# A change to a kernel

A Trainium2 kernel in raw Bass. Each change is traced through the code before it is run; then its result is given, and at the end why.

## The inputs

From the reference program:

~~~python
D_MODEL = 1024
BATCH = 1
SEQ = 128
DEPTH = 2
DEC_BATCH = 1
DEC_SEQ = 256
PAST_LEN = 128
GRID_W = 64
HEAD_DIM = 64
MIX_WIDTH = D_MODEL
GROUP_WIDTH = MIX_WIDTH // 4
ATTN_HEADS = GROUP_WIDTH // HEAD_DIM
ATTN_KV_HEADS = ATTN_HEADS // 2
ATTN_GROUP = ATTN_HEADS // ATTN_KV_HEADS
NA_HEADS = GROUP_WIDTH // HEAD_DIM
NA_KH = 8
NA_KW = 16
FOURIER_HEADS = 4
FOURIER_HEAD_W = GROUP_WIDTH // FOURIER_HEADS
POOL_WINDOWS = (2, 4, 8, 16)
POOL_GROUP_W = GROUP_WIDTH // len(POOL_WINDOWS)
Q_BLOCK = 128
ROPE_THETA = 10000.0
ATTN_SCALE = HEAD_DIM ** -0.5
PEER_HEADS = 8
PEER_N_KEYS = 128
PEER_N_EXPERTS = PEER_N_KEYS * PEER_N_KEYS
PEER_KEY_DIM = 256
PEER_TOPK = 16
PEER_CHUNK = 128
ALPHA = (2 * DEPTH) ** 0.25
BETA = (8 * DEPTH) ** -0.25
LN_EPS = 1e-6
RMS_EPS = 1e-6
ADA_CHUNKS = 6
A_Q_W = ATTN_HEADS * HEAD_DIM
A_KV_W = ATTN_KV_HEADS * HEAD_DIM
IN_SPLITS = (A_Q_W, A_KV_W, A_KV_W, GROUP_WIDTH, GROUP_WIDTH, GROUP_WIDTH, GROUP_WIDTH, GROUP_WIDTH)
~~~

The reference program's inputs, by name, type and shape:

~~~text
x_prompt: float32 [1, 128, 1024]
x_sample: float32 [1, 256, 1024]
cache_attn_k: float32 [1, 2, 128, 2, 64]
cache_attn_v: float32 [1, 2, 128, 2, 64]
cache_na_k: float32 [1, 2, 128, 4, 64]
cache_na_v: float32 [1, 2, 128, 4, 64]
c: float32 [1, 1024]
c_ctx: float32 [1024]
w_ada: float32 [2, 1024, 6144]
b_ada: float32 [2, 6144]
w_in: float32 [2, 1024, 1792]
q_norm_g: float32 [2, 64]
k_norm_g: float32 [2, 64]
w_fourier: float32 [2, 256, 256]
na_bias: float32 [2, 4, 15, 31]
w_pool: float32 [2, 4, 64, 64]
pool_scale: float32 [2, 256]
w_out: float32 [2, 1024, 1024]
ln1_g: float32 [2, 1024]
ln1_b: float32 [2, 1024]
ln2_g: float32 [2, 1024]
ln2_b: float32 [2, 1024]
peer_wq: float32 [2, 1024, 2048]
peer_k1: float32 [2, 128, 128]
peer_k2: float32 [2, 128, 128]
peer_u: float32 [2, 16384, 1024]
peer_v: float32 [2, 16384, 1024]
~~~

## The kernel

This version passes the check below. Parts that the changes do not touch are left out, as marked.

~~~python
from contextlib import ExitStack
import concourse.bass as bass
from concourse import mybir
F32 = mybir.dt.float32
U32 = mybir.dt.uint32
ALU = mybir.AluOpType
ACT = mybir.ActivationFunctionType
AX_X = mybir.AxisListType.X
P = 128
D = 1024
KC = D // P
DEPTH = 2
HD = 64
GRID_W = 64
NA_KH = 8
NA_KW = 16
NB = 3
T = NB * P
BLOCKS = list(range(NB))
KEYS = T + P
HEADS = 8
TOPK = 16
PICKS = HEADS * TOPK
N_KEYS = 128
EXPERTS = N_KEYS * N_KEYS
ALPHA = (2 * DEPTH) ** 0.25
EPS = 1e-6
WT = 256
RING = 3
SLOTS = 4
GROUP = 4
BODY = 4
LOW = -3.0e38
ADA_T, IN_T, OUT_T, Q_T = 24, 7, 4, 8
PICKS_IT = BODY * GROUP
ITS = PICKS // PICKS_IT
EARLY = 2
TAIL = 3
# ... lines 39 to 41 left out
T_AQ, T_AKV, T_FX, T_NQ, T_NK, T_NV, T_PX = range(7)
JOBS = [(b, m, h) for b in range(NB) for m in range(2) for h in range(4)]
KEY_LO = [0, P, P]
KEY_HI = [P, KEYS, KEYS]
TURNS = 2 + NB + 1 + NB + 2 * NB + 2
INS = 5 * NB + 4
def cols_at(l):
    return ADA_T // RING + (1 + ADA_T) * l
def in_at(l, j, b):
    before = sum(2 if i in (T_NQ, T_NK) else NB for i in range(j))
    return INS * l + before + b + 1
def stream(b):
    return 0 if b == 0 else 1
class Steps:
    def __init__(self, eng):
        self.eng, self.taken, self.given = eng, {}, {}
    def take(self, sem, n=1, unit=1):
        k = self.taken[sem.name] = self.taken.get(sem.name, 0) + n
        self.eng.wait_ge(sem, k * unit)
    def free(self, sem, depth):
        k = self.taken[sem.name] = self.taken.get(sem.name, 0) + 1
        if k > depth:
            self.eng.wait_ge(sem, k - depth)
    def give(self, ins, sem):
        self.given[sem.name] = self.given.get(sem.name, 0) + 1
        ins.then_inc(sem, 1)
    def step(self, ins, sem):
        self.give(ins, sem)
        self.eng.wait_ge(sem, self.given[sem.name])
def program(nc, ins, outs):
    with ExitStack() as ctx:
        def sb(name, shape, dt=F32):
            return ctx.enter_context(nc.sbuf_tensor(name, shape, dt))
        def sem(name):
            return ctx.enter_context(nc.semaphore(name))
        ps = ctx.enter_context(nc.psum_tensor("ps", [P, 8, 512], F32))
        ps_turn = ps[:, 0:2, :].rearrange("p a n -> p (a n)")
        ps_proj = [ps[:, 2 + i, :] for i in range(2)]
        ps_sc = [ps[:, 4 + i, :] for i in range(2)]
        ps_pt = ps[:, 6, :]
        ps_o = ps[:, 7, :]
# ... lines 83 to 86 left out
        hT = sb("hT", [P, KC, T])
# ... lines 88 to 91 left out
        mixT = sb("mixT", [P, KC, T])
# ... lines 93 to 136 left out
        def part(shape):
            n = 1
            for s in shape:
                n *= s
            v = room[:, at[0]:at[0] + n]
            at[0] += n
            assert at[0] <= 2 * SLOTS * D
            return v
# ... lines 145 to 151 left out
        probT = part([2, 3 * P]).rearrange("p (s n) -> p s n", s=2)
# ... lines 153 to 170 left out
        def small(shape, dt=F32):
            n = 1
            for s in shape:
                n *= s
            v = mix_flat[:, at[0]:at[0] + n]
            at[0] += n
            assert at[0] <= KC * T
            return v if dt == F32 else v.bitcast(dt)
        scr = small([NB * 2, N_KEYS]).rearrange("p (i n) -> p i n", i=NB * 2)
        cand = small([TOPK, TOPK])
# ... lines 181 to 193 left out
        dots = sb("dots", [P, GROUP])
        gelu = sb("gelu", [P, GROUP])
        weight = sb("weight", [P, GROUP])
        diag = sb("diag", [P, SLOTS, P])
        w_landed = [sem(f"w_landed{i}") for i in range(RING)]
        w_free = sem("w_free")
        ada_tile_in = sem("ada_tile_in")
        row_done = sem("row_done")
        row_copied = sem("row_copied")
        col_done = sem("col_done")
        col_free = sem("col_free")
        consts_in = sem("consts_in")
        tables_in = sem("tables_in")
        small_in = [sem(f"small_in{l}") for l in range(DEPTH)]
        small_used = sem("small_used")
        ln1_in = sem("ln1_in")
        ln2_in = sem("ln2_in")
        ln1_used = sem("ln1_used")
        ln2_used = sem("ln2_used")
        pool_ready = sem("pool_ready")
        turn_ready = sem("turn_ready")
        turn_free = sem("turn_free")
        proj_ready = sem("proj_ready")
        proj_free = sem("proj_free")
        ada_ready = sem("ada_ready")
# ... lines 219 to 223 left out
        std_ready = sem("std_ready")
        xhat_ready = sem("xhat_ready")
        hT_ready = sem("hT_ready")
        h2_ready = sem("h2_ready")
        in_ready = sem("in_ready")
# ... lines 229 to 236 left out
        mix_side_ready = sem("mix_side_ready")
# ... lines 238 to 243 left out
        probT_ready = sem("probT_ready")
        o_ready = sem("o_ready")
        o_free = sem("o_free")
        mo_ready = sem("mo_ready")
        mo_free = sem("mo_free")
# ... lines 249 to 260 left out
        gelu_ready = sem("gelu_ready")
        weight_ready = sem("weight_ready")
        diag_ready = sem("diag_ready")
        y_cleared = sem("y_cleared")
        y_free = sem("y_free")
        x_ready = sem("x_ready")
        out_done = sem("out_done")
        w_view = [w.rearrange("l (k p) n -> l p k n", p=P)
                  for w in (ins["w_ada"], ins["w_in"], ins["w_out"], ins["peer_wq"])]
        table_u = ins["peer_u"].rearrange("l e d -> (l e) d")
        table_v = ins["peer_v"].rearrange("l e d -> (l e) d")
        block = ctx.enter_context(nc.Block())
        def load_small(eng, l):
            def load(dst, src, s):
                eng.dma_start(dst, src).then_inc(s, 16)
            load(b_row[0:6 * KC, :], ins["b_ada"][l].rearrange("(k p) -> k p", p=P), small_in[l])
            load(cache_k[:, 0:P], ins["cache_attn_k"][0, l].rearrange("t h d -> t (h d)"), small_in[l])
            load(cache_k[:, P:3 * P], ins["cache_na_k"][0, l].rearrange("t h d -> t (h d)"), small_in[l])
            load(av[:, 3, :], ins["cache_attn_v"][0, l].rearrange("t h d -> t (h d)"), small_in[l])
            load(nv[:, 3, :], ins["cache_na_v"][0, l].rearrange("t h d -> t (h d)"), small_in[l])
            for h in range(6):
                g = ins["q_norm_g" if h < 4 else "k_norm_g"][l:l + 1, :]
                load(qk_g[:, h, :], g.to_broadcast([P, HD]), small_in[l])
            load(wf[:], ins["w_fourier"][l].rearrange("(c p) n -> p c n", p=P), small_in[l])
            for g in range(4):
                load(wp[64 * (g % 2):64 * (g % 2) + 64, g // 2, :], ins["w_pool"][l, g], small_in[l])
            load(b_row[6 * KC:6 * KC + 2, :], ins["pool_scale"][l].rearrange("(c p) -> c p", p=P), small_in[l])
            load(k12[:, 0, :], ins["peer_k1"][l], small_in[l])
            load(k12[:, 1, :], ins["peer_k2"][l], small_in[l])
            for r in range(4):
                for h in range(4):
                    load(na_b[64 * (r % 2):64 * (r % 2) + 64, r // 2, h, 0:2 * P].rearrange("p (a b) -> p a b", a=4),
                         ins["na_bias_slid"][l, h, :, NA_KH - 1 - r:NA_KH + 3 - r, :], small_in[l])
        @block.sync
        def _(sp):
            sp.sem_inc(w_free, RING)
            with sp.Fori(0, ADA_T // RING) as i:
                for s in range(RING):
                    sp.wait_ge(w_free, i * RING + s + 1)
                    sp.dma_start(ring[:, s], w_view[0][0][:, :, bass.ds((i * RING + s) * WT, WT)]).then_inc(w_landed[s], 16)
            n = ADA_T
            def map_tile(l, i):
                if isinstance(i, int) and i == 0:
                    sp.wait_ge(mo_ready, (l + 1) * NB * OUT_T)
                sp.wait_ge(row_done, ADA_T * (l + 1) + i)
                cols_ = bass.ds(i * WT, WT) if not isinstance(i, int) else slice(i * WT, (i + 1) * WT)
                sp.dma_start(ada_tile[:], w_view[0][l + 1][:, :, cols_]).then_inc(ada_tile_in, 16)
            for l in range(DEPTH):
                maps = 0
                for w, tiles in zip(w_view[1:], (IN_T, OUT_T, Q_T)):
                    for j in range(tiles):
                        if tiles == OUT_T and j == RING:
                            if l > 0:
                                sp.wait_ge(row_done, ADA_T * (l + 1))
                            sp.dma_start(ada_tile[:], w[l][:, :, j * WT:(j + 1) * WT]).then_inc(ada_tile_in, 16)
                            continue
                        if tiles == Q_T and j >= EARLY + RING and l + 1 < DEPTH:
                            map_tile(l, maps)
                            maps += 1
                        sp.wait_ge(w_free, n + 1)
                        sp.dma_start(ring[:, n % RING], w[l][:, :, j * WT:(j + 1) * WT]).then_inc(w_landed[n % RING], 16)
                        n += 1
                if l + 1 < DEPTH:
# ... lines 324 to 328 left out
        def _(pool):
# ... lines 330 to 335 left out
            for t, name in ((dftL, "const_dft_latent"), (dftP, "const_dft_prompt"), (dftC, "const_dft_channel"),
                            (poolL, "const_pool_latent"), (poolP, "const_pool_prompt"), (rope, "const_rope"),
                            (na_mask, "const_na_mask")):
                pool.dma_start(t[:], ins[name]).then_inc(tables_in, 16)
            pool.wait_ge(tables_in, 16 * 7)
            pool.sem_inc(u_free, SLOTS)
            pool.sem_inc(v_free, SLOTS)
            for l in range(DEPTH):
# ... lines 344 to 350 left out
                for b in range(NB):
                    step = l * NB + b
                    def copy_cur(base, g):
                        ins_ = nc.gpsimd.tensor_copy(cur[:, g % BODY, :], idx[:, step % 2, bass.ds(base * BODY * GROUP + g * GROUP, GROUP)]
                                                     if not isinstance(base, int) else
                                                     idx[:, step % 2, (base * BODY + g) * GROUP:(base * BODY + g + 1) * GROUP])
                        ins_.then_inc(cur_ready, 1)
                        pool.wait_ge(cur_ready, step * (PICKS // GROUP) + base * BODY + g + 1)
                        pool.sem_inc(pool_pace, 1)
                    def gather_u(base, g, m):
                        pool.wait_ge(u_free, step * PICKS + base * (BODY * GROUP) + g * GROUP + m + 1)
                        pool.sem_inc(pool_pace, 1)
                        nc.gpsimd.indirect_dma_start(u_rows[:, m, :], None, table_u,
                                                     bass.IndirectOffsetOnAxis(cur[:, g % BODY, m:m + 1], 0)).then_inc(u_landed[m], 16)
                    def gather_v(base, g, m):
                        pool.wait_ge(v_free, step * PICKS + base * (BODY * GROUP) + g * GROUP + m + 1)
                        pool.sem_inc(pool_pace, 1)
                        nc.gpsimd.indirect_dma_start(v_rows[:, m, :], None, table_v,
                                                     bass.IndirectOffsetOnAxis(cur[:, g % BODY, m:m + 1], 0)).then_inc(v_landed[m], 16)
                    def body(base, last):
                        for g in range(BODY):
                            ahead = not (last and g == BODY - 1)
                            if ahead:
                                if g == BODY - 1:
                                    pool.wait_ge(idx_ready, step * HEADS + base + 2)
                                    pool.sem_inc(pool_pace, 1)
                                copy_cur(base, g + 1)
                            for m in range(GROUP):
                                if ahead:
                                    gather_u(base, g + 1, m)
                                gather_v(base, g, m)
# ... lines 382 to 387 left out
                    body(PICKS // (BODY * GROUP) - 1, True)
        @block.scalar
        def _(act):
            st = Steps(act)
            def load(dst, src, s):
                act.dma_start(dst, src).then_inc(s, 16)
            def load_ln(l, which, s):
                load(ln_g[:], ins[f"ln{which}_g"][l:l + 1, :].to_broadcast([P, D]), s)
                load(ln_b[:], ins[f"ln{which}_b"][l:l + 1, :].to_broadcast([P, D]), s)
            load(ident[:], ins["const_ident"], consts_in)
            load(crow[0:KC, :], ins["c_ctx"].rearrange("(k p) -> k p", p=P), consts_in)
            load(crow[KC:2 * KC, :], ins["c"][0].rearrange("(k p) -> k p", p=P), consts_in)
            load(x[:, 0, :], ins["x_prompt"][0], consts_in)
            load(x[:, 1:3, :], ins["x_sample"][0].rearrange("(b p) d -> p b d", p=P), consts_in)
            load_ln(0, 1, ln1_in)
            act.wait_ge(consts_in, 16 * 5)
            act.wait_ge(pool_ready, 1)
            act.sem_inc(col_free, 1)
            st.take(turn_ready)
            st.step(nc.scalar.activation(silu_c[:], ps_turn[:, 0:2 * KC].rearrange("p (s k) -> p s k", s=2),
                                         ACT.Silu), turn_free)
            def root(given, out, in_, scale, done):
                st.take(given)
                st.give(nc.scalar.activation(out, in_, ACT.Sqrt, bias=eps[:], scale=scale), done)
            def root_of(b):
                root(var_ready, std[:, b:b + 1], mv[:, b, 1:2], 1.0, std_ready)
            def root_all():
                root(var_ready, std[:], mv[:, :, 1], 1.0, std_ready)
            def copy_row(n, s):
                act.wait_ge(row_done, n + 1)
                nc.scalar.copy(ada_row[s], ps_row[s][0:2, 0:WT]).then_inc(row_copied, 1)
            def copy_col(n, dst, w):
                act.wait_ge(col_done, n + 1)
                nc.scalar.copy(dst, ps_o[:, 0:w]).then_inc(col_free, 1)
            def modulate(b, sh, sc):
                st.take(turn_ready)
                for k in range(KC):
                    ins_ = nc.scalar.activation(hT[:, k, b * P:(b + 1) * P], ps_turn[:, k * P:(k + 1) * P], ACT.Identity,
                                                bias=ada[:, sh + k, stream(b):stream(b) + 1],
                                                scale=ada[:, sc + k, stream(b):stream(b) + 1])
                st.step(ins_, turn_free)
                act.sem_inc(hT_ready, 1)
            def gates():
                for s in range(2):
                    st.take(turn_ready)
                    ins_ = nc.scalar.copy(gate[:, s, :], ps_turn)
                    st.step(ins_, turn_free)
                act.sem_inc(gate_ready, 1)
            for l in range(DEPTH):
# ... lines 437 to 448 left out
                def evacuate(*pairs, scale=1.0):
                    st.take(proj_ready)
                    src = ps_proj[st.taken["proj_ready"] % 2 ^ 1]
                    for dst, lo, hi in pairs:
                        part_ = src[:, lo:hi]
                        if len(dst.shape) == 4:
                            part_ = part_.rearrange("p (k g d) -> p k g d", k=2, g=2)
                        ins_ = nc.scalar.activation(dst, part_, ACT.Copy, scale=scale)
                    st.step(ins_, proj_free)
                    act.sem_inc(in_ready, 1)
# ... lines 459 to 488 left out
                act.dma_start(outs[4][0, l].rearrange("t h d -> t (h d)"), nk_out).then_inc(k_out_done, 16)
                def side(dst, lo, hi, plo=0, phi=P, scale=1.0, final=False):
                    st.take(proj_ready)
                    src = ps_proj[st.taken["proj_ready"] % 2 ^ 1]
                    st.step(nc.scalar.activation(dst, src[plo:phi, lo:hi], ACT.Copy, scale=scale), proj_free)
                    act.sem_inc(mix_side_ready if final else side_ready, 1)
# ... lines 495 to 508 left out
                for b in range(NB):
                    st.take(turn_ready)
                    nc.scalar.activation(aqT[:, :, b * P:(b + 1) * P], ps_turn[:, 0:2 * P].rearrange("p (c n) -> p c n", c=2),
                                         ACT.Copy, scale=0.125)
                    st.step(nc.scalar.copy(akT[:, b * P:(b + 1) * P], ps_turn[:, 2 * P:3 * P]), turn_free)
                    act.sem_inc(att_in_ready, 1)
                def copy_t(n):
                    b, m, h = JOBS[n]
                    w = KEY_HI[b] - KEY_LO[b]
                    st.take(pt_ready)
                    if n >= 2:
                        act.wait_ge(o_ready, l * len(JOBS) + n - 1)
                    st.step(nc.scalar.copy(probT[:, n % 2, 0:w], ps_pt[:, 0:w]), probT_ready)
                def exponent(n):
                    b, m, h = JOBS[n]
                    w = KEY_HI[b] - KEY_LO[b]
                    st.take(nmax_ready)
                    if n >= 2:
                        act.wait_ge(pt_ready, l * len(JOBS) + n - 1)
                    st.step(nc.scalar.activation(prob[:, n % 2, 0:w], ps_sc[n % 2][:, 0:w], ACT.Exp, bias=nmax[:, n % 2:n % 2 + 1],
                                                 accum_out=psums[:, n % 2:n % 2 + 1]), exp_ready)
                def head_out(n):
                    if n % 2:
                        b, m, h = JOBS[n]
                        act.wait_ge(o_ready, l * len(JOBS) + n + 1)
                        st.step(nc.scalar.copy(mixT[:, (4 if m else 0) + h // 2, b * P:(b + 1) * P], ps_o[:, 0:P]), o_free)
                for n in range(len(JOBS)):
                    exponent(n)
                    if n >= 1:
                        copy_t(n - 1)
                    if n >= 2:
                        head_out(n - 2)
                copy_t(len(JOBS) - 1)
                head_out(len(JOBS) - 2)
                head_out(len(JOBS) - 1)
                for b in range(NB):
                    root_of(b)
                    root_of(b)
# ... lines 547 to 549 left out
                def query(j, half):
                    st.take(proj_ready)
                    if j > 1:
                        act.wait_ge(top_ready, l * Q_T + j - 1)
                    st.step(nc.scalar.copy(qT[j % 2][:, half, :], ps_proj[st.taken["proj_ready"] % 2 ^ 1][:, 0:T]), proj_free)
                    act.sem_inc(qT_ready, 1)
                def back(b):
                    st.take(turn_ready)
                    st.step(nc.scalar.copy(h2[:, b, :], ps_turn), turn_free)
                    act.sem_inc(h2_ready, 1)
                for j in range(EARLY):
                    for half in range(2):
# ... lines 562 to 567 left out
                def weights_exp(turn, h=slice(0, HEADS)):
                    st.take(gexp_in)
                    st.give(nc.scalar.activation(gw[:, turn % 2, h], gw[:, turn % 2, h], ACT.Exp), gexp_out)
                weights_exp(l * NB, 0)
                def output(b):
                    if l + 1 == DEPTH:
                        act.wait_ge(x_ready, l * NB + b + 1)
                        dst = outs[0][0] if b == 0 else outs[1][0, (b - 1) * P:b * P, :]
                        act.dma_start(dst, x[:, b, :]).then_inc(out_done, 16)
                for b in range(NB):
# ... lines 578 to 592 left out
                    def group(base, g):
                        first = step * PICKS + base * (BODY * GROUP) + g * GROUP
                        turn = step * (PICKS // GROUP) + base * BODY + g
                        act.wait_ge(u_free, first + GROUP + SLOTS)
                        nc.scalar.activation(gelu[:], dots[:], ACT.Gelu).then_inc(gelu_ready, 1)
                        act.wait_ge(weight_ready, turn + 1)
                        for m in range(GROUP):
                            act.wait_ge(v_free, first + m + 1)
                            nc.scalar.activation(diag[:, m, :], ident[:], ACT.Copy,
                                                 scale=weight[:, m:m + 1]).then_inc(diag_ready, 1)
# ... lines 603 to 605 left out
                    if b == 0:
                        for i in range(1, ITS):
                            iteration(i)
                    else:
                        with act.Fori(1, ITS) as i:
                            iteration(i)
# ... lines 612 to 614 left out
                output(NB - 1)
                if l + 1 < DEPTH:
                    act.wait_ge(ln2_used, l + 1)
                    load_ln(l + 1, 1, ln1_in)
            act.wait_ge(out_done, 16 * (2 * DEPTH + NB))
            act.wait_ge(k_out_done, 32 * DEPTH)
        @block.vector
        def _(dve):
            st = Steps(dve)
            V = nc.vector
            def step(ins_):
                st.step(ins_, dve_step)
            dve.wait_ge(consts_in, 16 * 5)
            dve.wait_ge(pool_ready, 1)
            def spread(bs):
                for b in bs:
                    for half in range(2):
                        ins_ = V.bn_stats(stats[:, b, half, :], x[:, b, half * 512:(half + 1) * 512])
                step(ins_)
                for b in bs:
                    ins_ = V.bn_aggr(mv[:, b, :], stats[:, b].rearrange("p a b -> p (a b)"))
                st.step(ins_, var_ready)
            def inverse(bs):
                st.take(std_ready)
                step(V.reciprocal(rstd[:, bs[0]:bs[-1] + 1], std[:, bs[0]:bs[-1] + 1]))
            def normalize(dst, b):
                return V.tensor_scalar(dst, x[:, b, :], mv[:, b, 0:1], rstd[:, b:b + 1], ALU.subtract, ALU.mult)
            def post_norm(b, final):
                inverse([b])
                step(normalize(x[:, b, :], b))
                step(V.tensor_tensor(x[:, b, :], x[:, b, :], ln_g[:], ALU.mult))
                st.step(V.tensor_tensor(x[:, b, :], x[:, b, :], ln_b[:], ALU.add), final)
            def normalized(bs=BLOCKS):
                spread(bs)
                inverse(bs)
                for b in bs:
                    st.step(normalize(xhat[:, b, :], b), xhat_ready)
            for l in range(DEPTH):
                if l == 0:
                    normalized()
                    dve.wait_ge(tables_in, 16 * 7)
                dve.wait_ge(small_in[l], 16 * 35)
                dve.wait_ge(col_free, cols_at(l) + 2)
                step(V.tensor_tensor(ada[:], ada_raw[:, 0:96].rearrange("p (c s) -> p c s", s=2),
                                     ada_raw[:, 96:144].unsqueeze(2).to_broadcast([P, 6 * KC, 2]), ALU.add))
                V.tensor_scalar(ada[:, SC1:SC1 + KC, :], ada[:, SC1:SC1 + KC, :], 1.0, None, ALU.add)
                st.step(V.tensor_scalar(ada[:, SC2:SC2 + KC, :], ada[:, SC2:SC2 + KC, :], 1.0, None, ALU.add), ada_ready)
                if l > 0:
                    normalized()
                dve.wait_ge(in_ready, in_at(l, T_AKV, NB - 1))
                step(V.tensor_tensor(sq, qk[:], qk[:], ALU.mult))
                st.step(V.tensor_reduce(ss[:], sq, AX_X, ALU.add), ss_ready)
# ... lines 667 to 681 left out
                J = len(JOBS)
                def maximum(n):
                    b, m, h = JOBS[n]
                    w = KEY_HI[b] - KEY_LO[b]
                    st.take(s_ready)
                    src = ps_sc[n % 2][:, 0:w]
                    st.step(V.tensor_reduce(nmax[:, n % 2:n % 2 + 1], src, AX_X, ALU.max, negate=True), nmax_ready)
                def divide(n):
                    b, m, h = JOBS[n]
                    w = KEY_HI[b] - KEY_LO[b]
                    st.take(exp_ready)
                    step(V.reciprocal(pinv[:, n % 2:n % 2 + 1], psums[:, n % 2:n % 2 + 1]))
                    st.step(V.tensor_scalar(prob[:, n % 2, 0:w], prob[:, n % 2, 0:w], pinv[:, n % 2:n % 2 + 1], None,
                                            ALU.mult), prob_ready)
                maximum(0)
                for n in range(J):
                    if n + 1 < J:
                        maximum(n + 1)
                    divide(n)
                st.take(gate_ready)
                st.take(ln1_in, 2, 16)
                for b in range(NB):
                    for j in range(OUT_T):
                        c = slice(j * WT, (j + 1) * WT)
                        st.take(mo_ready)
                        st.step(V.tensor_tensor(mixed[:, c], ps_sc[(b * OUT_T + j) % 2][:, 0:WT], gate[:, stream(b), c], ALU.mult), mo_free)
                        step(V.scalar_tensor_tensor(x[:, b, c], x[:, b, c], ALPHA, mixed[:, c], ALU.mult, ALU.add))
                    spread([b])
                    post_norm(b, dve_step)
                    if b == NB - 1:
                        dve.sem_inc(gate_used, 1)
                        dve.sem_inc(ln1_used, 1)
                    normalized([b])
                def pick(b, h):
# ... lines 716 to 725 left out
                    if b == 0 or h == HEADS - 1:
                        st.give(ins_, gexp_in)
                    V.tensor_scalar(pos_ij[:, 0], pos, 4, None, ALU.logical_shift_right)
                    V.tensor_scalar(pos_ij[:, 1], pos, 15, None, ALU.bitwise_and)
# ... lines 730 to 740 left out
                def best_eight(j):
                    st.take(top_ready)
                    for i, (b, half) in enumerate(sides):
                        ins_ = V.max(best[:, b, half, j, 0:8], scores[i])
                    step(ins_)
                    for i, (b, half) in enumerate(sides):
                        V.max_index(best_i[:, b, half, j, 0:8], best[:, b, half, j, 0:8], scores[i])
                        ins_ = V.match_replace(scr[:, i, :], best[:, b, half, j, 0:8], scores[i], LOW)
                    st.step(ins_, top_free)
                def next_eight(j):
                    for i, (b, half) in enumerate(sides):
                        ins_ = V.max(best[:, b, half, j, 8:16], scr[:, i, :])
                    step(ins_)
                    for i, (b, half) in enumerate(sides):
                        ins_ = V.max_index(best_i[:, b, half, j, 8:16], best[:, b, half, j, 8:16], scr[:, i, :])
                    step(ins_)
                def shares(turn, h):
                    st.take(gexp_out)
                    n = h.stop - h.start
                    step(V.tensor_reduce(gsum[:, h], gw[:, turn % 2, h], AX_X, ALU.add))
                    step(V.reciprocal(gsum[:, h], gsum[:, h]))
                    step(V.tensor_tensor(gw[:, turn % 2, h], gw[:, turn % 2, h],
                                         gsum[:, h].unsqueeze(2).to_broadcast([P, n, TOPK]), ALU.mult))
# ... lines 764 to 770 left out
                st.take(ln2_in, 2, 16)
                dve.wait_ge(k_out_done, 32 * (l + 1))
                for b in range(NB):
                    turn = l * NB + b
# ... lines 775 to 777 left out
                    def group(base, g):
                        first = turn * PICKS + base * (BODY * GROUP) + g * GROUP
                        for m in range(GROUP):
                            row = turn * (PICKS // SLOTS) + base * BODY + g
                            dve.wait_ge(u_landed[m], (row + 1) * 16)
                            dve.wait_ge(u_free, first + m + SLOTS)
                            V.tensor_tensor_reduce(out=junk[:], in0=u_rows[:, m, :], in1=h2[:, b, :], scale=1.0, scalar=0.0,
                                                   op0=ALU.mult, op1=ALU.add, accum_out=dots[:, m:m + 1]).then_inc(u_free, 1)
                        if b == 0 and g == 0:
                            shares(turn, slice(base, base + 1))
                        dve.wait_ge(gelu_ready, turn * (PICKS // GROUP) + base * BODY + g + 1)
                        at_ = (bass.ds(base * (BODY * GROUP) + g * GROUP, GROUP) if not isinstance(base, int) else
                               slice((base * BODY + g) * GROUP, (base * BODY + g + 1) * GROUP))
                        V.tensor_tensor(weight[:], gelu[:], gflat[:, at_], ALU.mult).then_inc(weight_ready, 1)
                        dve.wait_ge(weight_ready, turn * (PICKS // GROUP) + base * BODY + g + 1)
                    def update(b):
                        last = l * NB + b
                        dve.wait_ge(v_free, (last + 1) * PICKS + SLOTS)
                        st.step(V.tensor_tensor(product, ps_y[b], gate[:, stream(b), :], ALU.mult), y_free)
                        step(V.scalar_tensor_tensor(x[:, b, :], x[:, b, :], ALPHA, product, ALU.mult, ALU.add))
                        spread([b])
# ... lines 799 to 825 left out
                dve.sem_inc(gate_used, 1)
                dve.sem_inc(ln2_used, 1)
        @block.tensor
        def _(pe):
            st = Steps(pe)
            M = nc.tensor
            zero_by = dftL[:].rearrange("p m k n -> p (m k n)")
            tiles = [ADA_T]
            def weights():
                n = tiles[0]
                tiles[0] += 1
                pe.wait_ge(w_landed[n % RING], 16 * (n // RING + 1))
                return ring[:, n % RING]
            def rows(w, s):
                for k in range(KC):
                    ins_ = M.matmul(ps_row[s][0:2, 0:WT], silu_c[:, :, k], w[:, k, :], start=(k == 0), stop=(k == KC - 1))
                return ins_
            def cols(s):
                for m in range(2):
                    ins_ = M.matmul(ps_o[:, 4 * s + 2 * m:4 * s + 2 * m + 2], ada_row[s][:, m * P:(m + 1) * P], ident[0:2, 0:2],
                                    start=True, stop=True)
                return ins_
            projs = [0]
            def proj():
                st.free(proj_free, 2)
                projs[0] += 1
                return ps_proj[(projs[0] - 1) % 2]
            def turn_in():
                st.free(turn_free, 1)
            pe.wait_ge(consts_in, 16 * 5)
            pe.wait_ge(pool_ready, 1)
            turn_in()
            st.give(M.transpose(ps_turn[:, 0:2 * KC], crow, ident[0:2 * KC, 0:2 * KC]), turn_ready)
            pe.wait_ge(turn_free, 1)
            def transposes(b):
                for k in range(KC):
                    ins_ = M.transpose(ps_turn[:, k * P:(k + 1) * P], xhat[:, b, k * P:(k + 1) * P], ident[:])
                st.give(ins_, turn_ready)
            def gates(g):
                for s in range(2):
                    turn_in()
                    for k in range(KC):
                        ins_ = M.matmul(ps_turn[:, k * P:(k + 1) * P], ada[:, g + k, s:s + 1].to_broadcast([P, P]), ident[:],
                                        start=True, stop=True)
                    st.give(ins_, turn_ready)
            for l in range(DEPTH):
                J = len(JOBS)
                if l == 0:
                    with pe.Fori(0, ADA_T // RING) as i:
# ... lines 875 to 878 left out
                        for s in range(RING):
                            pe.wait_ge(row_copied, i * RING + s + 1)
                            pe.sem_inc(w_free, 1)
                            ins_ = cols(s)
                        ins_.then_inc(col_done, 1)
                if l == 0:
                    pe.wait_ge(tables_in, 16 * 7)
                pe.wait_ge(small_in[l], 16 * 35)
                pe.wait_ge(col_free, cols_at(l) + 1)
                M.transpose(ps_o[:, 0:50], b_row[:], ident[0:6 * KC + 2, 0:6 * KC + 2]).then_inc(col_done, 1)
                if l > 0:
                    pe.wait_ge(y_free, NB * l)
                for b in range(NB):
                    st.take(xhat_ready)
                    turn_in()
                    transposes(b)
                st.take(hT_ready, NB)
                for j in range(IN_T):
                    if j == T_PX:
                        st.take(ada_ready)
                        gates(G1)
                    w = weights()
                    if j in (T_NQ, T_NK):
                        for c in range(2):
                            out = proj()
                            for k in range(KC):
                                ins_ = M.matmul(out[:, 0:T], w[:, k, c * P:(c + 1) * P], hT[:, k, :], start=(k == 0), stop=(k == KC - 1))
                            if c == 0:
                                st.give(ins_, proj_ready)
                    else:
                        for b in range(NB):
                            out = proj()
                            for k in range(KC):
                                ins_ = M.matmul(out[:, 0:WT], hT[:, k, b * P:(b + 1) * P], w[:, k, :], start=(k == 0), stop=(k == KC - 1))
                            if b < NB - 1:
                                st.give(ins_, proj_ready)
                    st.give(ins_, proj_ready)
                    pe.wait_ge(proj_ready, st.given["proj_ready"])
                    pe.sem_inc(w_free, 1)
                pe.wait_ge(in_ready, in_at(l, T_PX, NB - 1))
                turn_in()
                for c in range(3):
                    M.transpose(ps_turn[:, c * P:(c + 1) * P], cache_k[:, c * P:(c + 1) * P], ident[:])
                for c in range(2):
                    M.transpose(ps_turn[:, 512 + c * P:512 + (c + 1) * P], k12[:, c, :], ident[:])
                for c in range(2):
                    ins_ = M.transpose(ps_turn[:, 768 + c * P:768 + (c + 1) * P], nkT[:, c, 0:P], ident[:])
                st.give(ins_, turn_ready)
                for c in range(2):
                    for m in range(2):
                        out = proj()
                        cc = slice(c * P, (c + 1) * P)
                        M.matmul(out[:, 0:P], fx[:, 0, cc], dftP[:, m, :], start=True, stop=True)
                        for k in range(2):
                            ins_ = M.matmul(out[:, P:T], fx[:, 1 + k, cc], dftL[:, m, k, :], start=(k == 0), stop=(k == 1))
                        st.give(ins_, proj_ready)
                st.take(side_ready, 4)
                for c in range(2):
                    out = proj()
                    for m in range(2):
                        ins_ = M.matmul(out[:, 0:T], dftC[:, m, :], dT[:, c, m, :], start=(m == 0), stop=(m == 1))
                    st.give(ins_, proj_ready)
                for c in range(2):
                    out = proj()
                    for g in (2 * c, 2 * c + 1):
                        lo, cc = 64 * (g % 2), slice(g * HD, (g + 1) * HD)
                        M.matmul(out[lo:lo + 64, 0:P], px[:, 0, cc], poolP[:, g, :], start=True, stop=True)
                        for k in range(2):
                            ins_ = M.matmul(out[lo:lo + 64, P:T], px[:, 1 + k, cc], poolL[:, g, k, :], start=(k == 0), stop=(k == 1))
# ... lines 948 to 960 left out
                for b in range(NB):
# ... lines 962 to 966 left out
                    for g in range(2):
                        M.transpose(ps_turn[:, g * P:(g + 1) * P], qk[:, b, 2 * g:2 * g + 2, :].rearrange("p h d -> p (h d)"), ident[:])
                    st.give(M.transpose(ps_turn[:, 2 * P:3 * P], qk[:, b, 4:6, :].rearrange("p h d -> p (h d)"), ident[:]), turn_ready)
                pe.wait_ge(att_in_ready, (l + 1) * (1 + NB))
                st.take(bias_ready)
                def scores(n):
                    b, m, h = JOBS[n]
                    lo, hi = KEY_LO[b], KEY_HI[b]
                    q, keys = (nqT, nkT[:, h // 2, :]) if m else (aqT, akT)
                    r, c = (h % 2, h // 2) if m else (h // 2, h % 2)
                    if n >= 2:
                        pe.wait_ge(exp_ready, l * J + n - 1)
                    near = m and b
                    ins_ = M.matmul(ps_sc[n % 2][:, 0:hi - lo], q[64 * r:64 * r + 64, c, b * P:(b + 1) * P],
                                    keys[64 * r:64 * r + 64, lo:hi], start=True, stop=not near)
                    if near:
                        ins_ = M.matmul(ps_sc[n % 2][:, 0:hi - lo], ident[:], na_b[:, b - 1, h, :], start=False, stop=True)
                    st.give(ins_, s_ready)
                def turn_probs(n):
                    b, m, h = JOBS[n]
                    st.take(prob_ready)
                    if n >= 1:
                        pe.wait_ge(probT_ready, l * J + n)
                    for k in range((KEY_HI[b] - KEY_LO[b]) // P):
                        ins_ = M.transpose(ps_pt[:, k * P:(k + 1) * P], prob[:, n % 2, k * P:(k + 1) * P], ident[:])
                    st.give(ins_, pt_ready)
                def values(n):
                    b, m, h = JOBS[n]
                    st.take(probT_ready)
                    if n % 2 == 0:
                        st.free(o_free, 1)
                    nk = (KEY_HI[b] - KEY_LO[b]) // P
                    lo = 64 * (h % 2)
                    v = nv[:, :, h * HD:(h + 1) * HD] if m else av[:, :, (h // 2) * HD:(h // 2 + 1) * HD]
                    for k in range(nk):
                        ins_ = M.matmul(ps_o[lo:lo + 64, 0:P], v[:, KEY_LO[b] // P + k, :], probT[:, n % 2, k * P:(k + 1) * P],
                                        start=(k == 0), stop=(k == nk - 1))
                    st.give(ins_, o_ready)
                scores(0)
                for n in range(J):
                    if n + 1 < J:
                        scores(n + 1)
                    turn_probs(n)
                    if n >= 1:
                        values(n - 1)
                values(J - 1)
                st.take(mix_side_ready, 4)
                pe.wait_ge(o_free, (l + 1) * J // 2)
                ws = [weights() for j in range(RING)] + [ada_tile]
                pe.wait_ge(ada_tile_in, 16 * (l * (1 + ADA_T) + 1))
                def norm_turn():
                    b = turned[0]
                    turned[0] += 1
                    st.take(xhat_ready)
                    turn_in()
                    transposes(b)
                turned = [0]
                for b in range(NB):
                    for j in range(OUT_T):
                        st.free(mo_free, 2)
                        for k in range(KC):
                            ins_ = M.matmul(ps_sc[(b * OUT_T + j) % 2][:, 0:WT], mixT[:, k, b * P:(b + 1) * P], ws[j][:, k, :],
                                            start=(k == 0), stop=(k == KC - 1))
                        st.give(ins_, mo_ready)
                    if b > 0:
                        norm_turn()
                pe.wait_ge(mo_ready, st.given["mo_ready"])
                pe.sem_inc(w_free, RING)
                norm_turn()
                st.take(hT_ready, NB)
                def key_scores(j):
                    st.take(qT_ready, 2)
                    if j == 0:
                        pe.wait_ge(mo_free, (l + 1) * OUT_T * NB)
                    st.free(top_free, 1)
                    for b in range(NB):
                        for half in range(2):
                            i = b * 2 + half
                            ins_ = M.matmul(ps_top[:, i * P:(i + 1) * P], qT[j % 2][:, half, b * P:(b + 1) * P], k12T[:, half, :],
                                            start=True, stop=True)
                    st.give(ins_, top_ready)
                def query(j, half, w):
                    out = proj()
                    for k in range(KC):
                        ins_ = M.matmul(out[:, 0:T], w[:, k, half * P:(half + 1) * P], hT[:, k, :], start=(k == 0), stop=(k == KC - 1))
                    st.give(ins_, proj_ready)
                    if half:
                        pe.wait_ge(proj_ready, st.given["proj_ready"])
                        pe.sem_inc(w_free, 1)
                def back(b):
                    turn_in()
                    for k in range(KC):
                        ins_ = M.transpose(ps_turn[:, k * P:(k + 1) * P], hT[:, k, b * P:(b + 1) * P], ident[:])
                    st.give(ins_, turn_ready)
                for j in range(EARLY):
                    w = weights()
                    for half in range(2):
                        query(j, half, w)
                    back(j)
                    key_scores(j)
                for b in range(EARLY, NB):
                    back(b)
                gates(G2)
                pe.wait_ge(top_ready, l * Q_T + EARLY)
                pe.sem_inc(small_used, 1)
                for b in range(NB):
                    turn = l * NB + b
# ... lines 1074 to 1083 left out
                    def group(base, g):
                        first = turn * PICKS + base * (BODY * GROUP) + g * GROUP
                        for m in range(GROUP):
                            pe.wait_ge(diag_ready, first + m + 1)
                            pe.wait_ge(v_landed[m], (turn * (PICKS // SLOTS) + base * BODY + g + 1) * 16)
                            for half in range(2):
                                ins_ = M.matmul(y[:, half * 512:(half + 1) * 512], diag[:, m, :],
                                                v_rows[:, m, half * 512:(half + 1) * 512], start=False, stop=True,
                                                skip_group_check=True)
                            ins_.then_inc(v_free, 1)
                    def next_map(i, g):
                        n = b * ITS + i
                        if g == 2:
                            pe.wait_ge(ada_tile_in, 16 * (l * (1 + ADA_T) + 1 + n + 1))
                            rows(ada_tile, 0).then_inc(row_done, 1)
                        if g == 3:
                            pe.wait_ge(row_copied, n + ADA_T + 1)
                            pe.wait_ge(col_free, n + ADA_T // RING + 2)
                            cols(0).then_inc(col_done, 1)
                    def iteration(i):
                        for g in range(BODY):
                            group(i, g)
                            if b == 0 and i + EARLY < HEADS:
                                if g == 0:
                                    w = weights()
                                if g < 2:
                                    query(i + EARLY, g, w)
                                if g == 3:
                                    key_scores(i + EARLY)
                            if l + 1 < DEPTH:
                                next_map(i, g)
# ... lines 1115 to 1120 left out
_INS = ["x_prompt", "x_sample", "cache_attn_k", "cache_attn_v", "cache_na_k", "cache_na_v", "c", "c_ctx", "w_ada", "b_ada",
        "w_in", "q_norm_g", "k_norm_g", "w_fourier", "w_pool", "pool_scale", "w_out", "ln1_g", "ln1_b",
        "ln2_g", "ln2_b", "peer_wq", "peer_k1", "peer_k2", "peer_u", "peer_v"]
_OUTS = [(1, 128, 1024), (1, 256, 1024), (1, 2, 128, 2, 64), (1, 2, 128, 2, 64), (1, 2, 128, 4, 64), (1, 2, 128, 4, 64)]
def constants():
    import numpy as np
    def dft(n):
        a = 2 * np.pi * (np.outer(np.arange(n), np.arange(n)) % n) / n
        return np.cos(a), np.sin(a)
# ... lines 1130 to 1136 left out
    def pool(n):
        m = np.zeros((4, n, n))
        for g, w in enumerate((2, 4, 8, 16)):
            for t in range(n):
                lo, hi = np.clip([t - w // 2, t - w // 2 + w], 0, n)
                m[g, lo:hi, t] = 1.0 / (hi - lo)
                m[g, t, t] -= 1.0
        return m
# ... lines 1145 to 1160 left out
def slide(table):
    import numpy as np
    off = GRID_W - NA_KW
    wide = np.pad(table, ((0, 0), (0, 0), (0, 0), (off, off)))
    return np.stack([wide[..., GRID_W - 1 - qc:2 * GRID_W - 1 - qc] for qc in range(GRID_W)], axis=2)
def kernel(**inputs):
# ... lines 1167 to 1173 left out
    for name, a in [(n, inputs[n]) for n in _INS] + laid_out + list(constants().items()):
        a = _np.ascontiguousarray(a)
        arrays[f"in_{name}_dram"] = a
        args[name] = nc.dram_tensor(f"in_{name}_dram", a.shape, _mybir.dt.from_np(a.dtype), kind="ExternalInput").ap()
    outs = [nc.dram_tensor(f"out_{i}_dram", shape, _mybir.dt.float32, kind="ExternalOutput").ap()
# ... lines 1179 to 1183 left out
~~~

## The check

Each version is built for the chip and then run in the instruction-level simulator with its race detector on. The run must end, and the outputs must be finite and agree with the reference within bounds. A version can fail by a data race, a semaphore race, a deadlock, NaN or inf, wrong values, a read of memory that it has not written, or a refusal by the build. The simulator fills memory that was never written with NaN and refuses most reads of bytes that still belong to an earlier tile.

## Change 1, to the kernel above

~~~diff
--- before.py
+++ after.py
@@ -203,6 +203,7 @@
         col_done = sem("col_done")
         col_free = sem("col_free")
         consts_in = sem("consts_in")
+        x_in = sem("x_in")
         tables_in = sem("tables_in")
         small_in = [sem(f"small_in{l}") for l in range(DEPTH)]
         small_used = sem("small_used")
@@ -270,6 +271,9 @@
         table_u = ins["peer_u"].rearrange("l e d -> (l e) d")
         table_v = ins["peer_v"].rearrange("l e d -> (l e) d")
         block = ctx.enter_context(nc.Block())
+        def pair_out(n):
+            at_ = n // 2 % 2 * P
+            return ps_o[:, at_:at_ + P]
         def load_small(eng, l):
             def load(dst, src, s):
                 eng.dma_start(dst, src).then_inc(s, 16)
@@ -397,10 +401,10 @@
             load(ident[:], ins["const_ident"], consts_in)
             load(crow[0:KC, :], ins["c_ctx"].rearrange("(k p) -> k p", p=P), consts_in)
             load(crow[KC:2 * KC, :], ins["c"][0].rearrange("(k p) -> k p", p=P), consts_in)
-            load(x[:, 0, :], ins["x_prompt"][0], consts_in)
-            load(x[:, 1:3, :], ins["x_sample"][0].rearrange("(b p) d -> p b d", p=P), consts_in)
+            load(x[:, 0, :], ins["x_prompt"][0], x_in)
+            load(x[:, 1:3, :], ins["x_sample"][0].rearrange("(b p) d -> p b d", p=P), x_in)
             load_ln(0, 1, ln1_in)
-            act.wait_ge(consts_in, 16 * 5)
+            act.wait_ge(consts_in, 16 * 3)
             act.wait_ge(pool_ready, 1)
             act.sem_inc(col_free, 1)
             st.take(turn_ready)
@@ -531,7 +535,7 @@
                     if n % 2:
                         b, m, h = JOBS[n]
                         act.wait_ge(o_ready, l * len(JOBS) + n + 1)
-                        st.step(nc.scalar.copy(mixT[:, (4 if m else 0) + h // 2, b * P:(b + 1) * P], ps_o[:, 0:P]), o_free)
+                        st.step(nc.scalar.copy(mixT[:, (4 if m else 0) + h // 2, b * P:(b + 1) * P], pair_out(n)), o_free)
                 for n in range(len(JOBS)):
                     exponent(n)
                     if n >= 1:
@@ -624,7 +628,7 @@
             V = nc.vector
             def step(ins_):
                 st.step(ins_, dve_step)
-            dve.wait_ge(consts_in, 16 * 5)
+            dve.wait_ge(consts_in, 16 * 3)
             dve.wait_ge(pool_ready, 1)
             def spread(bs):
                 for b in bs:
@@ -651,6 +655,7 @@
                     st.step(normalize(xhat[:, b, :], b), xhat_ready)
             for l in range(DEPTH):
                 if l == 0:
+                    dve.wait_ge(x_in, 16 * 2)
                     normalized()
                     dve.wait_ge(tables_in, 16 * 7)
                 dve.wait_ge(small_in[l], 16 * 35)
@@ -695,9 +700,9 @@
                                             ALU.mult), prob_ready)
                 maximum(0)
                 for n in range(J):
+                    divide(n)
                     if n + 1 < J:
                         maximum(n + 1)
-                    divide(n)
                 st.take(gate_ready)
                 st.take(ln1_in, 2, 16)
                 for b in range(NB):
@@ -852,7 +857,7 @@
                 return ps_proj[(projs[0] - 1) % 2]
             def turn_in():
                 st.free(turn_free, 1)
-            pe.wait_ge(consts_in, 16 * 5)
+            pe.wait_ge(consts_in, 16 * 3)
             pe.wait_ge(pool_ready, 1)
             turn_in()
             st.give(M.transpose(ps_turn[:, 0:2 * KC], crow, ident[0:2 * KC, 0:2 * KC]), turn_ready)
@@ -888,12 +893,26 @@
                 M.transpose(ps_o[:, 0:50], b_row[:], ident[0:6 * KC + 2, 0:6 * KC + 2]).then_inc(col_done, 1)
                 if l > 0:
                     pe.wait_ge(y_free, NB * l)
-                for b in range(NB):
-                    st.take(xhat_ready)
-                    turn_in()
-                    transposes(b)
-                st.take(hT_ready, NB)
-                for j in range(IN_T):
+                def project(b, w):
+                    out = proj()
+                    for k in range(KC):
+                        ins_ = M.matmul(out[:, 0:WT], hT[:, k, b * P:(b + 1) * P], w[:, k, :], start=(k == 0), stop=(k == KC - 1))
+                    st.give(ins_, proj_ready)
+                def used():
+                    pe.wait_ge(proj_ready, st.given["proj_ready"])
+                    pe.sem_inc(w_free, 1)
+                for b in range(NB + 1):
+                    if b < NB:
+                        st.take(xhat_ready)
+                        turn_in()
+                        transposes(b)
+                    if b == 0:
+                        w = weights()
+                    else:
+                        st.take(hT_ready)
+                        project(b - 1, w)
+                used()
+                for j in range(1, IN_T):
                     if j == T_PX:
                         st.take(ada_ready)
                         gates(G1)
@@ -903,18 +922,11 @@
                             out = proj()
                             for k in range(KC):
                                 ins_ = M.matmul(out[:, 0:T], w[:, k, c * P:(c + 1) * P], hT[:, k, :], start=(k == 0), stop=(k == KC - 1))
-                            if c == 0:
-                                st.give(ins_, proj_ready)
+                            st.give(ins_, proj_ready)
                     else:
                         for b in range(NB):
-                            out = proj()
-                            for k in range(KC):
-                                ins_ = M.matmul(out[:, 0:WT], hT[:, k, b * P:(b + 1) * P], w[:, k, :], start=(k == 0), stop=(k == KC - 1))
-                            if b < NB - 1:
-                                st.give(ins_, proj_ready)
-                    st.give(ins_, proj_ready)
-                    pe.wait_ge(proj_ready, st.given["proj_ready"])
-                    pe.sem_inc(w_free, 1)
+                            project(b, w)
+                    used()
                 pe.wait_ge(in_ready, in_at(l, T_PX, NB - 1))
                 turn_in()
                 for c in range(3):
@@ -994,12 +1006,12 @@
                     b, m, h = JOBS[n]
                     st.take(probT_ready)
                     if n % 2 == 0:
-                        st.free(o_free, 1)
+                        st.free(o_free, 2)
                     nk = (KEY_HI[b] - KEY_LO[b]) // P
                     lo = 64 * (h % 2)
                     v = nv[:, :, h * HD:(h + 1) * HD] if m else av[:, :, (h // 2) * HD:(h // 2 + 1) * HD]
                     for k in range(nk):
-                        ins_ = M.matmul(ps_o[lo:lo + 64, 0:P], v[:, KEY_LO[b] // P + k, :], probT[:, n % 2, k * P:(k + 1) * P],
+                        ins_ = M.matmul(pair_out(n)[lo:lo + 64, :], v[:, KEY_LO[b] // P + k, :], probT[:, n % 2, k * P:(k + 1) * P],
                                         start=(k == 0), stop=(k == nk - 1))
                     st.give(ins_, o_ready)
                 scores(0)
@@ -1051,8 +1063,7 @@
                         ins_ = M.matmul(out[:, 0:T], w[:, k, half * P:(half + 1) * P], hT[:, k, :], start=(k == 0), stop=(k == KC - 1))
                     st.give(ins_, proj_ready)
                     if half:
-                        pe.wait_ge(proj_ready, st.given["proj_ready"])
-                        pe.sem_inc(w_free, 1)
+                        used()
                 def back(b):
                     turn_in()
                     for k in range(KC):
~~~

### Trace

1. The hunks, in order.
- New semaphore `x_in`.
- New helper `pair_out(n)`: columns `n // 2 % 2 * P` to `+P` of `ps_o`, which is `ps[:, 7, :]`, PSUM bank 7.
- ScalarE: the two loads of `x` signal `x_in`; its `consts_in` wait drops to `16 * 3`.
- `head_out` reads `pair_out(n)` instead of `ps_o[:, 0:P]`.
- VectorE: `consts_in` wait drops to `16 * 3`.
- VectorE: `dve.wait_ge(x_in, 16 * 2)` before the first `normalized()`.
- VectorE: `divide(n)` moves before `maximum(n + 1)`; touches `s_ready`, `nmax_ready`, `exp_ready`, `prob_ready`.
- TensorE: `consts_in` wait drops to `16 * 3`.
- TensorE: `project` and `used` added; weight tile j = 0 is interleaved with the transposes; touches `hT`, `hT_ready`, `turn_free`, `proj_ready`, `w_free`.
- TensorE: loop j = 1 to 6 uses `project` and `used`.
- `values`: `st.free(o_free, 2)` and output to `pair_out(n)`.
- `query` calls `used()`.

2. `consts_in` and `x_in`. Three printed loads remain on `consts_in` (`ident`, two halves of `crow`), total 48, and all three printed waits are at 48, the full count. `x_in` gets two loads, total 32, and is waited at 32. Is `x` read before that? The first printed reader is `bn_stats` in `spread`, reached through `normalized()`, directly behind `dve.wait_ge(x_in, 16 * 2)`. ScalarE reads `x` only in `output`, behind `x_ready`. GpSimd lines 330 to 335 are left out, so a further `consts_in` wait there cannot be checked.

3. Swapped VectorE order: can it deadlock? VectorE runs maximum(0), divide(0), maximum(1), divide(1). divide(0) needs exponent(0), which needs maximum(0). maximum(1) needs scores(1), issued before turn_probs(0) with no wait for n < 2. TensorE at n = 1 runs scores(2), waiting `exp_ready >= 1`, given by exponent(0); then turn_probs(1) needs `prob_ready >= 2` (divide(1), after exponent(1), after maximum(1)) and `probT_ready >= 1` (copy_t(0), after exponent(1) and turn_probs(0)). Each dependency points to an earlier step, so no cycle forms. `nmax` slot n % 2 is rewritten by maximum(n + 2) after divide(n + 1) has taken `exp_ready >= n + 2`, which covers the read in exponent(n). The last trip, n = 23, runs only divide(23).

4. Interleaved projection. TensorE at b = 0 transposes block 0 and waits for the weights. At b = 1, `turn_in()` waits for `turn_free` from modulate(0), transposes block 1, takes `hT_ready >= 1` and projects block 0. At b = 2 it takes 2 and projects block 1; at b = 3 it takes 3 and projects block 2. `modulate` raises `hT_ready` after `st.step(ins_, turn_free)`, so take number b covers block b − 1 provided the blocks are modulated in order; the calling lines 437 to 448 are left out. The number of takes stays 3. `proj()` for block 2 needs evacuate(0), which ScalarE reaches after modulate(2), and transposes(2) was issued before project(1). No cycle there.

5. Counts of `proj_ready` and `w_free`. Before, each tile gave NB or 2 increments; now `project` gives one per block and the `T_NQ`, `T_NK` branch gives one per c, the same totals. `used()` raises `w_free` once for j = 0 and once for each of j = 1 to 6, seven in all, matching `IN_T`. `weights()` is called in the same sequence. `used` is defined inside the layer loop before `query` runs, and its body equals the two removed lines.

6. Bank 7, counts first. J = 24 jobs, 12 pairs per layer. values(n) for even n calls `st.free(o_free, 2)`; in layer 0 this is call k = n / 2 + 1 and waits only when k > 2, for `o_free >= k − 2`.
- n = 0: k = 1, no wait, writes partitions 0 to 63, columns 0 to 127.
- n = 1: writes partitions 64 to 127, columns 0 to 127.
- n = 2: k = 2, no wait, writes partitions 0 to 63, columns 128 to 255.
- n = 4: k = 3, waits `o_free >= 1`, head_out(1), then rewrites columns 0 to 127.
- n = 22: k = 12, waits `o_free >= 10`, head_out(19), the last reader of columns 128 to 255.
By address, each column range is reused only after its reader.

7. Are the two column ranges separate for the hardware? A bank holds 512 fp32 columns, so columns 0 to 255 all lie in bank 7. head_out(1) reads all 128 partitions, columns 0 to 127, after `o_ready >= 2`. values(2) writes quadrants 0 and 1 of the same bank. What orders the two? The ScalarE order is exponent(3), copy_t(2), head_out(1). values(2) has `st.take(probT_ready)`, meaning `probT_ready >= 3`, given by copy_t(2). On TensorE it follows turn_probs(3), which needs `prob_ready >= 4` (divide(3), after exponent(3)) and `probT_ready >= 3`, again copy_t(2), and scores(4), which needs `exp_ready >= 3`. All of these come from ScalarE instructions ahead of head_out(1). In the other direction, head_out(1) waits only for values(1). The old `st.free(o_free, 1)` at k = 2 waited `o_free >= 1`, which was exactly this edge; the new depth removes it.

8. The Trainium skill, page "PSUM — Partial Sum Buffer", states that a TensorE write and a ScalarE read in one bank and quadrant collide even on disjoint columns, that the hardware does not arbitrate, and that guards must go by bank and quadrant. Both instructions are released by the completion of copy_t(2), so the ScalarE read of head_out(1) and the matmul of values(2) are unordered on quadrants 0 and 1 of bank 7. The pattern repeats: values(4) waits for head_out(1) only, not head_out(3); values(22) waits for head_out(19), not head_out(21). This is a bank conflict on every pair after the first.

9. Written-bits in bank 7. Each values(n) opens with `start=(k == 0)` and finishes its nk matmuls before the next group is issued. The same page states that the start clears bits and not data, so pair 0's finished result survives values(2). Values stay right apart from the collision.

10. Layer boundary. `pe.wait_ge(o_free, (l + 1) * J // 2)` waits for 12 in layer 0, covering every head_out before later use of `ps_o`. In layer 1 the first call is k = 13, waiting 11, already met.

11. Weighing. Steps 2 to 5, 9 and 10 close on printed lines. The missing order between head_out(1) and values(2) exists on every schedule and arises in layer 0 attention, with no printed fault ahead of it. The forecast is a data race of the PSUM bank-conflict kind on bank 7; a pass would need the detector to judge by address alone.

Verdict before the run: it fails with a data race (chance of passing: 14 in 100).

### Result

The version failed with a data race.

~~~text
PsumBankConflict: PSUM bank conflict (core 0): PE WRITE(ps) and the earlier Activation READ(ps) both use PSUM bank 7, partitions 0-31, and nothing orders them: the earlier instruction is Activation instruction #125 and engine PE is only synchronized with Activation instructions through #124.
Prior Instruction I-3169 : ACT TensorCopy wait:S[o_ready]>=2 out=[dt.float32@mixT_set:[[3072, 128], [1, 128]]] in=[dt.float32@ps_set+3584:[[4096, 128], [1, 128]]]  update:S[o_free]++1
Current Instruction I-10963 :  PE Matmult wait:S[probT_ready]>=3 out=[dt.float32@ps_set+3712:[[4096, 64], [1, 128]]] in=[dt.float32@room_set+5376:[[8192, 128], [1, 128]], dt.float32@av_set+64:[[512, 128], [1, 64]]] start_tensor_calc=True stop_tensor_calc=True tile_size=(128, 64) tile_position=(0, 0)  update:S[o_ready]++1
~~~

## Trying a fix

Steps 7 and 8 found this. The ScalarE read at `ps_set+3584` is head_out(1), bank 7 column 0; the TensorE write at `ps_set+3712`, column 128, is values(2), released at `probT_ready` 3. Depth 2 needs two banks: bank 1, the upper half of `ps_turn`, is idle through attention.

~~~diff
--- before.py
+++ after.py
@@ -273,6 +273,5 @@
         block = ctx.enter_context(nc.Block())
         def pair_out(n):
-            at_ = n // 2 % 2 * P
-            return ps_o[:, at_:at_ + P]
+            return ps_turn[:, 512:512 + P] if n // 2 % 2 else ps_o[:, 0:P]
         def load_small(eng, l):
             def load(dst, src, s):
~~~

Even pairs use bank 7 and odd pairs bank 1, so `st.free(o_free, 2)` waits for the last reader of the same bank. Before attention, the full `att_in_ready` count puts the printed ScalarE reads of `ps_turn` behind TensorE; afterwards the full `o_free` wait precedes `norm_turn`. No count or allocation changes. The risk is a left-out user of bank 1 during attention, in VectorE work or `ps_y`; that looks unlikely, and a pass is expected. Chance of passing: 90 in 100.

The patched version passed the check.

The patched version passed in the simulator; it was not run on a chip. The patch cures the fault: the two slots now lie in banks 7 and 1, so `st.free(o_free, 2)` guards whole banks, and no wait is added. It gives up no part of the change. "is idle through attention" rests in part on left-out lines of VectorE, ScalarE and TensorE and on those of `ps_y`; the pass reports no conflict there. The try states one order the wrong way round: the `att_in_ready` wait puts TensorE's attention matmuls behind the ScalarE reads of `ps_turn`, and one of the increments that it counts is given in left-out lines.

## Why change 1 failed

The rule that decides the case comes from the Trainium skill, page "PSUM — Partial Sum Buffer": two engines must not touch one bank and quadrant unordered, even on disjoint columns. Before the change, `st.free(o_free, 1)` at n = 2 waited `o_free >= 1`, which put `values(2)` behind the copy in `head_out(1)`. Where the two accesses overlap in time, a chip raises a collision error and the colliding reader mostly gets wrong data.

The trace in hindsight. The forecast was right. Steps 7 and 8 decided it, and both hold. One remark of step 11 is false: it says that steps 2 to 5 close on printed lines, while steps 2 and 4 rest in part on lines that are left out. The message settles the doubt of step 11: the detector judges by bank and partitions, not by address alone. Step 2 rested on left-out GpSimd lines and step 4 on the left-out calls of `modulate`; the patched version keeps both edits and passes, so neither held a fault that the check reports.

To carry over. When a PSUM output is double-buffered and the free-slot wait is deepened from 1 to 2, check that the two slots lie in different banks or in different quadrants, or that some other wait orders the accesses, since disjoint column ranges of one bank and quadrant still collide between TensorE and the engine that reads them, ScalarE or VectorE. A bank borrowed for the second slot must have the earlier accesses of other engines ordered before the first write, and their later ones after the last read, by waits that are already there or by new ones.
